# A change to a kernel

A Trainium2 kernel in Tile. Each change is traced through the code before it is run; then its result is given, and at the end why.

## The inputs

From the reference program:

~~~python
D_MODEL = 1024
BATCH = 1
SEQ = 1024
DEPTH = 2
DEC_BATCH = 8
DEC_SEQ = 1
PAST_LEN = 4096
PAGE_SIZE = 128
N_A_LAYERS = DEPTH // 2
N_B_LAYERS = DEPTH - N_A_LAYERS
EXPAND = 2
D_INNER = EXPAND * D_MODEL
A_HEAD = 64
A_HEADS = D_INNER // A_HEAD
DECAY_LORA = 64
ICLR_LORA = 64
VRES_LORA = 32
GN_EPS = A_HEAD * 1e-5
B_HEADS = 16
QK_NOPE = 128
QK_ROPE = 64
V_HEAD = D_INNER // B_HEADS
KV_LORA = 256
Q_LORA = 384
ROPE_THETA = 10000.0
Q_BLOCK = 128
NORM_EPS = 1e-6
ATTN_SCALE = (QK_NOPE + QK_ROPE) ** -0.5
kernel_name = 'yoco_rwkv7_mla_decoder_step'
F32 = jnp.float32
~~~

The reference program's inputs, by name, type and shape:

~~~text
x_prompt: float32 [1, 1024, 1024]
x_sample: float32 [8, 1, 1024]
state_wkv: float32 [1, 8, 32, 64, 64]
state_shift: float32 [1, 8, 1024]
cache_ckv: float32 [320, 128, 256]
cache_kpe: float32 [320, 128, 64]
page_table: int32 [8, 32]
a_norm_w: float32 [1, 1024]
a_mix: float32 [1, 6, 1024]
a_w_in: float32 [1, 4, 1024, 2048]
a_w0: float32 [1, 2048]
a_w1: float32 [1, 1024, 64]
a_w2: float32 [1, 64, 2048]
a_a0: float32 [1, 2048]
a_a1: float32 [1, 1024, 64]
a_a2: float32 [1, 64, 2048]
a_v0: float32 [0, 2048]
a_v1: float32 [0, 1024, 32]
a_v2: float32 [0, 32, 2048]
a_k_k: float32 [1, 2048]
a_k_a: float32 [1, 2048]
a_r_k: float32 [1, 32, 64]
a_lnx_w: float32 [1, 2048]
a_lnx_b: float32 [1, 2048]
a_w_out: float32 [1, 2048, 1024]
kv_in_norm_w: float32 [1024]
w_dkv: float32 [1024, 320]
kv_norm_w: float32 [256]
w_uk: float32 [256, 16, 128]
w_uv: float32 [256, 16, 128]
b_norm_w: float32 [1, 1024]
b_w_in: float32 [1, 1024, 2432]
b_q_norm_w: float32 [1, 384]
b_w_uq: float32 [1, 384, 3072]
b_w_out: float32 [1, 2048, 1024]
final_norm_w: float32 [1024]
~~~

## The kernel

This version passes the check below. Parts that the changes do not touch are left out, as marked.

~~~python
import math
from contextlib import ExitStack
import numpy as np
import concourse.bass as bass
import concourse.tile as tile
from concourse import mybir
from concourse.bass import ds, ts
from concourse._compat import with_exitstack
F32 = mybir.dt.float32
F32R = mybir.dt.float32r
BF16 = mybir.dt.bfloat16
I32 = mybir.dt.int32
AF = mybir.ActivationFunctionType
ALU = mybir.AluOpType
AX = mybir.AxisListType
PSUM = bass.MemoryType.PSUM
DRAM = bass.MemoryType.DRAM
P = 128
D = 1024
S = 1024
NB = 8
T = S + NB
DI = 2048
KT = D // P
KI = DI // P
H = 32
C = 32
NC = S // C
NQ = 344
# ... lines 30 to 47 left out
def tile_yoco(ctx, tc, A, O, dbg=None):
    nc = tc.nc
    V, G, ACT, PE, SY = nc.vector, nc.gpsimd, nc.scalar, nc.tensor, nc.sync
    def mm(out, lhsT, rhs, start, stop):
        PE.matmul(out, lhsT=lhsT, rhs=rhs, start=start, stop=stop)
    def mm3(out, lh, ll, rh, rl, first, last):
        mm(out, lh, rh, first, False)
        mm(out, lh, rl, False, False)
        mm(out, ll, rh, False, last)
    def hi(out, in_, eng=None):
        if eng is None:
            ACT.copy(out, in_)
        else:
            eng.tensor_copy(out, in_)
    def lo(out, in_, hi_, eng=None):
        (eng or V).tensor_tensor(out, in_, hi_.bitcast(F32), ALU.subtract)
# ... lines 64 to 66 left out
    xT_d = scr("xT_d", (KT, P, T))
    hT_d = scr("hT_d", (KT, P, T))
    rT_d = scr("rT_d", (KI, P, T))
    zT_d = scr("zT_d", (KI, P, T))
    ra_d = scr("ra_d", (KI, P, NC, 64))
    xz_d = scr("xz_d", (2, NC, 64, KI, P))
    v_d = scr("v_d", (2, S, 16, 64))
    vs_d = scr("vs_d", (NB, DI))
    oz_d = scr("oz_d", (KI, P, T))
    n_d = scr("n_d", (KI, 2, NC, C, C))
    u_d = scr("u_d", (8, P, C, C))
# ... lines 78 to 83 left out
    ident = ctab[:, C_ID:C_ID + 128]
# ... lines 85 to 103 left out
    cstA = ca.enter_context(tc.tile_pool(name="cstA", bufs=1))
    gC = cstA.tile([P, KI, NC], F32, name="gC")
    bon = cstA.tile([P, 8, H], F32, name="bon")
    osT = cstA.tile([P, KI, NB], F32, name="osT")
    rkb = cstA.tile([P, KI, 2], F32, name="rkb")
    SM = cstA.tile([P, 5, KI, NB], F32, name="SM")
    dxs = cstA.tile([P, KT, NB], F32, name="dxs")
    with tc.tile_pool(name="vl", bufs=1) as vl, tc.tile_pool(name="vp", bufs=1, space=PSUM) as vp:
# ... lines 112 to 133 left out
        pb = vp.tile([P, nB], F32, name="pb")
        PE.transpose(pb, rb, ident[:nB, :nB])
        V.tensor_copy(vecB, pb)
    def vA(name, t):
        i = v16.index(name) * 16 + t
        return vecA[:, i:i + 1]
    def vB(name, t):
        i = voff[name] + t
        return vecB[:, i:i + 1]
# ... lines 143 to 156 left out
    def merge(*gs):
        live = [[0.0, 1.0 / n, g] for g, n in gs]
        while live:
            x = min(live, key=lambda q: q[0])
            try:
                next(x[2])
                x[0] += x[1]
            except StopIteration:
                live.remove(x)
    def run(g):
        for _ in g:
            pass
    w_in = A["a_w_in"][0]
    def wcols(i, c0, n):
        return w_in[i][:, c0:c0 + n].rearrange("(k p) c -> p k c", p=P)
    def wsplit(pool, src, nk, n, nm, tag="w", bufs=2, rb=1, eng=None):
        raw = pool.tile([P, nk, n], F32, tag=tag + "r", name=nm + "r", bufs=rb)
        SY.dma_start(raw, src)
        a = pool.tile([P, nk, n], F32R, tag=tag + "h", name=nm + "h", bufs=bufs)
        b = pool.tile([P, nk, n], F32R, tag=tag + "l", name=nm + "l", bufs=bufs)
        hi(a, raw)
        lo(b, raw, a, eng or G)
        return a, b
    def phase_a():
        with ExitStack() as px:
            ps = px.enter_context(tc.tile_pool(name="psa", bufs=8, space=PSUM))
            def psum(name, tag="ps", bufs=None):
                return ps.tile([P, 512], F32, tag=tag, name=name, bufs=bufs)
            hx = px.enter_context(ExitStack())
            hp = hx.enter_context(tc.tile_pool(name="hp", bufs=1, side="right"))
# ... lines 187 to 189 left out
            lp = ax.enter_context(tc.tile_pool(name="lora", bufs=1))
            th = [lp.tile([P, T], F32R, name=f"th{i}") for i in range(2)]
            with tc.tile_pool(name="xin", bufs=1) as xp:
# ... lines 193 to 247 left out
            mp = ax.enter_context(tc.tile_pool(name="mixed", bufs=1))
            mh = [mp.tile([P, T], F32R, name=f"mh{k}") for k in range(KT)]
            ml = [mp.tile([P, T], F32R, name=f"ml{k}") for k in range(KT)]
            def make_mixed(mixt, i, again=False):
                for k in range(KT):
                    if again:
                        h_ = mixt.tile([P, T], F32, tag="h2", name=f"h2_{k}")
                        ACT.dma_start(h_, hT_d[k])
                        d_ = mixt.tile([P, T], F32, tag="d2", name=f"d2_{k}")
                        G.tensor_tensor(d_[:, 1:S], h_[:, 0:S - 1], h_[:, 1:S], ALU.subtract)
                        V.tensor_scalar(d_[:, 0:1], h_[:, 0:1], -1.0, None, ALU.mult)
                        V.tensor_copy(d_[:, S:T], dxs[:, k, :])
                    else:
                        h_, d_ = hT[k], dxT[k]
                    mf = mixt.tile([P, T], F32, tag="mf", name=f"mf{i}_{k}")
                    V.scalar_tensor_tensor(mf, d_, vB("a_mix", 8 * i + k), h_, ALU.mult, ALU.add)
                    hi(mh[k], mf)
                    lo(ml[k], mf, mh[k])
            nsl = [slice(n * NQ, (n + 1) * NQ) for n in range(3)]
            def proj(wh, wlo, cols, nm, kt_outer=False):
                out = [[psum(f"{nm}_{c}_{n}") for n in range(3)] for c in cols]
                items = [(i, n) for i in range(len(cols)) for n in range(3)]
                order = ([(k, i, n) for k in range(KT) for i, n in items] if kt_outer
                         else [(k, i, n) for i, n in items for k in range(KT)])
                for k, i, n in order:
                    c0 = cols[i]
                    mm3(out[i][n][:, :NQ], wh[:, k, c0:c0 + P], wlo[:, k, c0:c0 + P], mh[k][:, nsl[n]],
                        ml[k][:, nsl[n]], k == 0, k == KT - 1)
                return out
            with tc.tile_pool(name="w1p", bufs=1) as wp:
                w1 = wp.tile([P, KT, P], F32, name="w1")
# ... lines 279 to 283 left out
                        V.tensor_scalar(wm[:, k, ts(li, 64)], w1[:, k, ts(li, 64)], vB("a_mix", 8 * (4 + li) + k),
                                        None, ALU.mult)
# ... lines 286 to 292 left out
                acc = [psum(f"l{n}") for n in range(3)]
# ... lines 294 to 308 left out
            with tc.tile_pool(name="w2p", bufs=1) as wp, tc.tile_pool(name="mx2", bufs=2) as mixt:
                nxt = wsplit(wp, wcols(0, 0, 256), KT, 256, "wr0")
                make_mixed(mixt, 0)
                for cb in range(8):
                    wh, wlo = nxt
                    if cb < 7:
                        nxt = wsplit(wp, wcols(0, 256 * cb + 256, 256), KT, 256, f"wr{cb + 1}")
                    else:
                        nxt = wsplit(wp, wcols(2, 0, 256), KT, 256, "wv0")
                    ko = cb in (0, 7)
                    for j in range(1 if ko else 2):
                        for i, p3 in enumerate(proj(wh, wlo, [0, P] if ko else [j * P], f"r{cb}_{j}", ko)):
                            row = mixt.tile([P, T], F32, tag="mf", name=f"rr{cb}{i}{j}")
# ... lines 322 to 325 left out
                for cb in range(8):
                    wh, wlo = nxt
                    if cb < 7:
                        nxt = wsplit(wp, wcols(2, 256 * cb + 256, 256), KT, 256, f"wv{cb + 1}")
                    ko = cb in (0, 7)
# ... lines 331 to 341 left out
                    for tt, n in tts:
                        o_ = pv[tt // 2][:n, ts(tt % 2, 256)]
                        sl = slice(tt * P, tt * P + n)
                        vt = mixt.tile([P, 2, 2, 64], F32, tag="vt", name=f"vt{cb}_{tt}", bufs=4)
                        if tt < 8:
                            src = o_.rearrange("p (q s d) -> p s q d", q=2, s=2)
                            (V.tensor_copy if tt % 2 else ACT.copy)(vt[:n], src)
                            SY.dma_start(v_d[:, sl, 2 * cb:2 * cb + 2, :].rearrange("s t q d -> t s (q d)"),
                                         vt.rearrange("p s q d -> p s (q d)"))
                        else:
                            V.tensor_copy(vt[:n].rearrange("p s q d -> p (s q d)"), o_)
# ... lines 353 to 364 stand in the diff
                fl = lambda t_: t_.rearrange("p c t -> p (c t)")
                def kload(ct):
                    d = st[ct] = {}
                    d["w"] = wsplit(wp, wcols(1, P * ct, P), KT, P, f"wk{ct}")
                    raw = wp.tile([P, P], F32, tag="l2r", name=f"l2r{ct}", bufs=2)
                    SY.dma_start(raw[0:64], A["a_w2"][0][:, ts(ct, P)])
                    SY.dma_start(raw[64:128], A["a_a2"][0][:, ts(ct, P)])
                    s2 = [wp.tile([P, P], F32R, tag=f"l2h{i}", name=f"l2h{i}_{ct}", bufs=2) for i in range(2)]
                    l2 = wp.tile([P, P], F32R, tag="l2l", name=f"l2l{ct}", bufs=2)
# ... lines 374 to 379 left out
                    R = d["R"] = kp.tile([P, T], F32, tag="R", name=f"R{ct}")
                    SY.dma_start(R, rT_d[ct])
                def ua(ct):
                    d = st[ct]
                    d["TW"] = kp.tile([P, T], F32, tag="TW", name=f"TW{ct}")
                    d["TA"] = kp.tile([P, T], F32, tag="TA", name=f"TA{ct}", bufs=2)
                    for i, dst in enumerate((d["TW"], d["TA"])):
                        me = slice(64 * i, 64 * i + 64)
                        for n in range(3):
                            p_ = psum(f"u{i}_{ct}_{n}")
# ... lines 390 to 403 stand in the diff
                    for n in range(3):
# ... lines 405 to 445 stand in the diff
                    XS = kp.tile([P, NC, P], F32, tag="XS", name=f"XS{ct}")
                    nts = kp.tile([P, NC, C], F32, tag="nts", name=f"nts{ct}")
                    for g in range(4):
                        p_ = psum(f"sc{ct}_{g}")
                        p3 = p_.rearrange("p (q t) -> p q t", t=64)
                        for q in range(8):
                            c = 8 * g + q
                            mm(p3[64:128, q, :], BK[0:64, c, :], RA[0:64, c, :], True, True)
                            mm(p3[0:64, q, :], BK[64:128, c, :], RA[64:128, c, :], True, True)
                        cs = slice(8 * g, 8 * g + 8)
# ... lines 456 to 461 stand in the diff
                            PE.transpose(p_[:, ts(m, P)], BK[:, 8 * g + 2 * m:8 * g + 2 * m + 2, :], ident)
                        v4 = p_.rearrange("p (m s d) -> p m s d", m=4, s=2)
                        x4 = XS[:, 8 * g:8 * g + 8, 0:64].rearrange("p (m u) d -> p m u d", u=2)
                        for u in range(2):
# ... lines 466 to 540 stand in the diff
        V.tensor_reduce(m, y, AX.X, ALU.add)
        V.tensor_scalar(m, m, 1.0 / 64, None, ALU.mult)
        yield
        G.tensor_tensor(y, y, bc(m), ALU.subtract)
        yield
        yield
        ACT.activation(sq, y, AF.Square)
        yield
        V.tensor_reduce(rs, sq, AX.X, ALU.add)
        V.tensor_scalar(rs, rs, 1.0 / 64, GN_EPS, ALU.mult, ALU.add)
        yield
        ACT.activation(rs, rs, AF.Sqrt)
        yield
        V.reciprocal(rs, rs)
        V.tensor_tensor(y, y, bc(rs), ALU.mult)
        yield
    def sample_step(sp, psum):
        vs = sp.tile([P, 5, 2, 64], F32, name="vs")
# ... lines 559 to 562 left out
        vv = sp.tile([P, 2, 64], F32, name="vv")
        lw = sp.tile([P, P], F32, name="lw")
        rk = sp.tile([P, 2, 64], F32, name="rk")
        for q in range(16):
            rows = slice(8 * q, 8 * q + 8)
            SY.dma_start(vv[rows].rearrange("p a b -> p (a b)"), vs_d[:, ts(q, P)])
            ACT.dma_start(lw[rows], A["a_lnx_w"][0:1, ts(q, P)].to_broadcast([NB, P]))
            SY.dma_start(rk[rows].rearrange("p a b -> p (a b)"),
                         A["a_r_k"][:, 2 * q:2 * q + 2, :].rearrange("o h d -> o (h d)").to_broadcast([NB, P]))
        yield
# ... lines 573 to 589 stand in the diff
                G.tensor_tensor(st, st, bv(W_), ALU.mult)
# ... lines 591 to 597 stand in the diff
                G.tensor_tensor(tmp, bk(sa), bv(B_), ALU.mult)
                yield
# ... lines 600 to 610 stand in the diff
        t2 = sp.tile([P, 2, 64], F32, name="t2s")
        yield from group_norm(y, m, rs, t2, P)
        V.tensor_tensor(y, y, lw.rearrange("p (a b) -> p a b", a=2), ALU.mult)
        V.tensor_tensor(t2, vs[:, R_], vs[:, K_], ALU.mult)
        V.tensor_tensor(t2, t2, rk, ALU.mult)
        V.tensor_reduce(m, t2, AX.X, ALU.add)
        V.tensor_tensor(t2, vv, m.unsqueeze(2).to_broadcast([P, 2, 64]), ALU.mult)
        V.tensor_tensor(y, y, t2, ALU.add)
# ... lines 619 to 630 stand in the diff
            lnw = xp.tile([P, DI], F32, name="lnw")
            ACT.dma_start(lnw, A["a_lnx_w"].to_broadcast([P, DI]))
            for s_ in range(2):
                rows = slice(64 * s_, 64 * s_ + 64)
                for i in range(NX):
                    (V if i % 2 else G).tensor_copy(
                        XZ[s_][i][rows, :, 0:64],
                        ident[rows, 64 * s_:64 * s_ + 64].unsqueeze(1).to_broadcast([64, 16, 64]))
                V.memset(ST[s_][0], 0.0)
                V.memset(ST[s_][1], 0.0)
            def psum(tag, name, bufs):
                return ps.tile([P, 512], F32, tag=tag, name=name, bufs=bufs)
            Us = {}
            def load(c):
# ... lines 645 to 653 left out
                src = u_d.rearrange("q (j c) a t -> c j a q t", j=4)[c]
# ... lines 655 to 661 left out
            def step(c):
                B, ci = divmod(c, 4)
# ... lines 664 to 668 left out
                if ci == 0:
                    ys[B] = w2.tile([P, 16, 2, 64], F32, tag="y", name=f"y{B}")
# ... lines 671 to 674 left out
                for g in range(2):
                    rh = w2.tile([P, 4, 64], F32, tag=f"rh{g}", name=f"rhs{c}_{g}")
                    for h in range(16 * g, 16 * g + 16):
                        j, q, s_ = h % 4, h // 4, h % 2
# ... lines 679 to 682 left out
                for g in range(2):
                    for h in range(16 * g, 16 * g + 16):
                        j, q = h % 4, h // 4
                        mm(pa[ts(j, 32), q, :], U[ts(j, 32), q, :], rhs[g][ts(j, 32), q - 4 * g, :], True, True)
                    for j in range(4):
                        sl = slice(4 * g, 4 * g + 4)
                        t_ = cur[0][64:96] if j % 2 == 0 else cur[1][0:32]
                        d = t_.rearrange("p (q two) d -> p q two d", two=2)[:, sl, j // 2, :]
                        (V.tensor_copy if j % 2 else ACT.copy)(d, pa[ts(j, 32), sl, :])
# ... lines 692 to 698 stand in the diff
                        rows = slice(64 * s_, 64 * s_ + 64)
                        qs = slice(8 * g, 8 * g + 8)
                        V.tensor_tensor(nx[s_][rows, qs, :], y3[0:64],
# ... lines 702 to 761 stand in the diff
                dst = O[2][0, 0].rearrange("(q two s) v k -> s two v q k", two=2, s=2)[s_]
                for t_ in range(2):
                    SY.dma_start(dst[t_], so[ts(t_, 64)])
    def rstd_row(out, acc, n, pre="", newton=True):
# ... lines 766 to 772 stand in the diff
            w_ = A[wname][0]
            def ldw(oc):
                out = []
                for hf in range(2):
                    raw = wp.tile([P, 8, P], F32, tag="raw", name=f"{wname}r{oc}{hf}")
                    SY.dma_start(raw, w_[ts(hf, D), ts(oc, P)].rearrange("(k p) c -> p k c", p=P))
                    a = wp.tile([P, 8, P], F32R, tag=f"h{hf}", name=f"{wname}h{oc}{hf}", bufs=1)
                    b = wp.tile([P, 8, P], F32R, tag=f"l{hf}", name=f"{wname}l{oc}{hf}", bufs=1)
                    hi(a, raw)
                    lo(b, raw, a, G)
                    out.append((a, b))
                return out
# ... lines 785 to 790 stand in the diff
                if resid_d is not None:
                    SY.dma_start(x1T[:, oc, :], resid_d[oc])
                w2_ = ldw(oc)
                for n in range(3):
                    p_ = ps.tile([P, 512], F32, tag="ps", name=f"{wname}p{oc}{n}")
                    sl = slice(n * NQ, (n + 1) * NQ)
                    for k in range(KI):
                        a, b = w2_[k // 8]
                        mm3(p_[:, :NQ], a[:, k % 8], b[:, k % 8], oh[k][:, sl], ol[k][:, sl], k == 0, k == KI - 1)
                    V.tensor_tensor(x1T[:, oc, sl], p_[:, :NQ], x1T[:, oc, sl], ALU.add)
                sq = wp.tile([P, T], F32, tag="row", name=f"{wname}sq{oc}")
                ACT.activation(sq, x1T[:, oc, :], AF.Square)
                for n in range(3):
                    sl = slice(n * NQ, (n + 1) * NQ)
                    mm(acc[n][:, :NQ], ones, sq[:, sl], oc == 0, oc == KT - 1)
    def phase_b():
        with ExitStack() as px:
            sx = px.enter_context(tc.tile_pool(name="sx", bufs=1))
            xx = px.enter_context(ExitStack())
            xr = xx.enter_context(tc.tile_pool(name="xres", bufs=1, side="right"))
            x1T = xr.tile([P, KT, T], F32, name="x1T")
# ... lines 812 to 818 stand in the diff
                kc = xr2.tile([P, 2, T], F32R, name="kc")
                kl = xr2.tile([P, 2, T], F32R, name="kl")
                kph = xr2.tile([P, T], F32R, name="kph")
                kpl = xr2.tile([P, T], F32R, name="kpl")
                cks = sx.tile([P, 2, NB], F32, name="cks")
                kps = sx.tile([64, NB], F32, name="kps")
                ckn = sx.tile([NB, KVL], F32, name="ckn")
# ... lines 826 to 828 left out
                with ExitStack() as bx:
                    mp = bx.enter_context(tc.tile_pool(name="bm", bufs=1, side="right"))
                    wp = bx.enter_context(tc.tile_pool(name="bw", bufs=2, side="right"))
                    cx = bx.enter_context(ExitStack())
                    rp = cx.enter_context(tc.tile_pool(name="br", bufs=1, side="right"))
                    ps = bx.enter_context(tc.tile_pool(name="psb", bufs=8, space=PSUM))
                    def psum(name):
                        return ps.tile([P, 512], F32, tag="ps", name=name)
                    def split_x(rp, wn):
                        h_, l_ = [], []
                        for k in range(KT):
                            t_ = rp.tile([P, T], F32, tag="t", name=f"{wn}t{k}", bufs=2)
# ... lines 841 to 856 left out
                    def proj(wab, xh, xl, n_out, nm):
                        out = []
                        for n in range(3):
                            p_ = psum(f"{nm}_{n}")
                            sl = slice(n * NQ, (n + 1) * NQ)
                            for k in range(KT):
                                mm3(p_[:n_out, :NQ], wab[0][:, k, :n_out], wab[1][:, k, :n_out], xh[k][:, sl], xl[k][:, sl],
                                    k == 0, k == KT - 1)
                            out.append(p_)
                        return out
# ... lines 867 to 870 left out
                    for c in range(2):
                        p3 = proj(wload(A["w_dkv"], c * P, P, f"dkv{c}"), xh, xl, P, f"dkv{c}")
# ... lines 873 to 875 left out
                    p3 = proj(wload(A["w_dkv"], 2 * P, 64, "dkv2"), xh, xl, 64, "dkv2")
                    kp = rp.tile([64, T], F32, name="kp")
# ... lines 878 to 891 left out
                    acc = [psum(f"ca{n}") for n in range(3)]
# ... lines 893 to 924 left out
                    rp = bx.enter_context(tc.tile_pool(name="br2", bufs=1, side="right"))
# ... lines 926 to 958 left out
                with ExitStack() as bx:
                    wp = bx.enter_context(tc.tile_pool(name="aw", bufs=1))
                    hp = bx.enter_context(tc.tile_pool(name="ah", bufs=1))
# ... lines 962 to 970 left out
                    def psum(name):
                        return ps.tile([P, 512], F32, tag="ps", name=name, bufs=2)
# ... lines 973 to 1039 left out
                        vh = hp.tile([P, 8, 256], F32R, tag="vh", name=f"vh{hp_}")
# ... lines 1041 to 1097 left out
            xr = px.enter_context(tc.tile_pool(name="xres2", bufs=1, side="right"))
            x1T = xr.tile([P, KT, T], F32, name="x1Tb")
            RS = xr.tile([P, T], F32, name="RSb")
            with tc.tile_pool(name="psA5", bufs=1, space=PSUM) as pa, tc.tile_pool(name="psA6", bufs=5, space=PSUM) as pb:
# ... lines 1102 to 1104 left out
            with tc.tile_pool(name="fin", bufs=2) as fp, tc.tile_pool(name="psF", bufs=4, space=PSUM) as pf:
# ... lines 1106 to 1118 left out
            sp = px.enter_context(tc.tile_pool(name="sa", bufs=1))
            lp = px.enter_context(tc.tile_pool(name="sl", bufs=2))
# ... lines 1121 to 1163 left out
                acc = ps.tile([P, 512], F32, tag="acc", name=f"sacc{J}", bufs=2)
# ... lines 1165 to 1225 left out
                acc = ps.tile([P, 512], F32, tag="acc", name=f"oacc{b}", bufs=2)
# ... lines 1227 to 1229 left out
                    vh = lp.tile([P, 4, KVL], F32R, tag="vh", name=f"vh{b}{J}")
# ... lines 1231 to 1283 left out
    inv = (10000.0 ** (-np.arange(32) / 32.0)).astype(np.float32)
# ... lines 1285 to 1310 left out
~~~

## The check

Each version is built for the chip and then run in the instruction-level simulator with its race detector on. The run must end, and the outputs must be finite and agree with the reference within bounds. A version can fail by a data race, a semaphore race, a deadlock, NaN or inf, wrong values, a read of memory that it has not written, or a refusal by the build. The simulator fills memory that was never written with NaN and refuses most reads of bytes that still belong to an earlier tile. Tile gives a tile its slot at its first write; tiles of one tag take their slots in the order in which the code first writes them, while other ready work may be reordered; a deadlock over slots is found when the kernel is built.

## Change 1, to the kernel above

~~~diff
--- before.py
+++ after.py
@@ -353,12 +353,12 @@
                             SY.dma_start(vs_d[:, ts(cb, 256)], vt[:n].rearrange("p s q d -> p (s q d)"))
                 make_mixed(mixt, 1)
             hx.close()
+            ivp = px.enter_context(tc.tile_pool(name="ivp", bufs=1, side="right"))
             with tc.tile_pool(name="kp", bufs=1) as kp, tc.tile_pool(name="w3p", bufs=1) as wp:
                 Wp = kp.tile([P, NC, 33], F32, name="Wp")
                 Wi = kp.tile([P, NC, 33], F32, name="Wi")
-                E0 = kp.tile([P, NC, 33], F32, name="E0")
-                for t_ in (Wp, Wi, E0):
-                    V.memset(t_, 0.0)
+                E0 = kp.tile([P, NC, 33], BF16, name="E0")
+                V.memset(E0, 0.0)
                 V.memset(E0[:, :, 0:1], 1.0)
                 st = {}
                 c3 = lambda t_: t_[:, :S].rearrange("p (c t) -> p c t", t=C)
@@ -390,14 +390,28 @@
                             mm(p_[:, :NQ], d["s2"][i], th[i][:, nsl[n]], True, False)
                             mm(p_[:, :NQ], d["l2"][me], th[i][me, nsl[n]], False, True)
                             ACT.activation(dst[:, nsl[n]], p_[:, :NQ], AF.Tanh, bias=dv[:, i, ct:ct + 1], scale=0.5)
+                        yield
                 def kproj(ct):
                     d = st[ct]
                     K = d["K"] = kp.tile([P, T], F32, tag="K", name=f"K{ct}", bufs=2)
-                    p3 = proj(d["w"][0], d["w"][1], [0], f"k{ct}", ct in (0, KI - 1))[0]
-                    for n in range(3):
-                        ACT.copy(K[:, nsl[n]], p3[n][:, :NQ])
                     SQ = d["SQ"] = kp.tile([P, T], F32, tag="SQ", name=f"SQ{ct}")
-                    ACT.activation(SQ, K, AF.Square, scale=vA("a_k_k", ct))
+                    w = d["w"]
+                    if ct == 0:
+                        p3 = proj(w[0], w[1], [0], f"k{ct}", True)[0]
+                        for n in range(3):
+                            ACT.copy(K[:, nsl[n]], p3[n][:, :NQ])
+                            ACT.activation(SQ[:, nsl[n]], p3[n][:, :NQ], AF.Square, scale=vA("a_k_k", ct))
+                        yield
+                    else:
+                        for n in range(3):
+                            p_ = psum(f"k{ct}_{n}")
+                            for k in range(KT):
+                                mm3(p_[:, :NQ], w[0][:, k], w[1][:, k], mh[k][:, nsl[n]], ml[k][:, nsl[n]],
+                                    k == 0, k == KT - 1)
+                                if k % 4 == 3:
+                                    yield
+                            ACT.copy(K[:, nsl[n]], p_[:, :NQ])
+                            ACT.activation(SQ[:, nsl[n]], p_[:, :NQ], AF.Square, scale=vA("a_k_k", ct))
                 def norm(ct):
                     d = st[ct]
                     RN = d["RN"] = kp.tile([P, T], F32, tag="RN", name=f"RN{ct}")
@@ -405,41 +419,57 @@
                         p_ = psum(f"ss{ct}_{n}")
                         mm(p_[:, :NQ], blk, d["SQ"][:, nsl[n]], True, True)
                         V.tensor_scalar(RN[:, nsl[n]], p_[:, :NQ], 1e-24, None, ALU.max)
+                    yield
                     ACT.activation(RN, RN, AF.Ln)
                     ACT.activation(RN, RN, AF.Exp, scale=-0.5)
+                    yield
                 def decay(ct):
                     d = st[ct]
                     TW = d["TW"]
+                    for t_ in (Wp, Wi):
+                        V.memset(t_[:, :, 0:1], 0.0)
                     ACT.activation(Wp[:, :, 1:33], c3(TW), AF.Exp, bias=cneg, scale=-0.5 * CDEC)
                     ACT.activation(Wi[:, :, 1:33], c3(TW), AF.Exp, bias=cpos, scale=0.5 * CDEC)
                     ACT.activation(SM[:, 1, ct, :], TW[:, S:T], AF.Exp, bias=cneg, scale=-0.5 * CDEC)
-                    Gm = d["Gm"] = kp.tile([P, NC, 33], F32, tag="Gm", name=f"Gm{ct}")
-                    Gi = d["Gi"] = kp.tile([P, NC, 33], F32, tag="Gi", name=f"Gi{ct}")
-                    V.tensor_tensor_scan(fl(Gm), fl(Wp), fl(E0), 0.0, ALU.mult, ALU.add)
-                    V.tensor_tensor_scan(fl(Gi), fl(Wi), fl(E0), 0.0, ALU.mult, ALU.add)
-                    V.tensor_copy(gC[:, ct, :], Gm[:, :, 32])
-                def mid(ct):
+                    yield
+                    V.tensor_tensor_scan(fl(Wp), fl(Wp), fl(E0), 0.0, ALU.mult, ALU.add)
+                    V.tensor_tensor_scan(fl(Wi), fl(Wi), fl(E0), 0.0, ALU.mult, ALU.add)
+                    V.tensor_copy(gC[:, ct, :], Wp[:, :, 32])
+                    yield
+                def mid1(ct):
                     d = st[ct]
-                    K, RN, TA, R, Gm, Gi = (d[x] for x in ("K", "RN", "TA", "R", "Gm", "Gi"))
-                    KK = d["SQ"]
-                    GG = kp.tile([P, T], F32, tag="GG", name=f"GG{ct}")
+                    K, TA, R = (d[x] for x in ("K", "TA", "R"))
+                    GG = d["GG"] = kp.tile([P, T], F32, tag="GG", name=f"GG{ct}")
                     RA = d["RA"] = kp.tile([P, NC, 64], F32, tag="RA", name=f"RA{ct}")
                     BK = d["BK"] = kp.tile([P, NC, 64], F32, tag="BK", name=f"BK{ct}")
                     V.tensor_scalar(GG, TA, dv[:, 2, ct:ct + 1], dv[:, 3, ct:ct + 1], ALU.mult, ALU.add)
                     V.tensor_scalar(TA, TA, -0.5, -0.5, ALU.mult, ALU.add)
+                    yield
                     V.tensor_tensor(GG, GG, K, ALU.mult)
-                    V.tensor_tensor(BK[:, :, 32:64], c3(GG), Gi[:, :, 1:33], ALU.mult)
-                    V.tensor_tensor(RA[:, :, 0:32], c3(R), Gm[:, :, 1:33], ALU.mult)
+                    yield
+                    V.tensor_tensor(BK[:, :, 32:64], c3(GG), Wi[:, :, 1:33], ALU.mult)
+                    yield
+                    V.tensor_tensor(RA[:, :, 0:32], c3(R), Wp[:, :, 1:33], ALU.mult)
+                    yield
+                def mid2(ct):
+                    d = st[ct]
+                    K, RN, TA, R, GG, RA, BK = (d[x] for x in ("K", "RN", "TA", "R", "GG", "RA", "BK"))
+                    KK = RN
                     V.scalar_tensor_tensor(KK, K, vA("a_k_k", ct), RN, ALU.mult, ALU.mult)
+                    yield
+                    V.tensor_tensor(RA[:, :, 32:64], c3(KK), Wp[:, :, 0:32], ALU.mult)
+                    yield
                     V.tensor_tensor(TA, TA, KK, ALU.mult)
-                    V.tensor_tensor(RA[:, :, 32:64], c3(KK), Gm[:, :, 0:32], ALU.mult)
-                    V.tensor_tensor(BK[:, :, 0:32], c3(TA), Gi[:, :, 1:33], ALU.mult)
-                    V.tensor_copy(SM[:, 0, ct, :], R[:, S:T])
-                    V.tensor_copy(SM[:, 2, ct, :], KK[:, S:T])
-                    V.tensor_copy(SM[:, 3, ct, :], TA[:, S:T])
-                    V.tensor_copy(SM[:, 4, ct, :], GG[:, S:T])
+                    yield
+                    V.tensor_tensor(BK[:, :, 0:32], c3(TA), Wi[:, :, 1:33], ALU.mult)
+                    yield
+                    G.tensor_copy(SM[:, 0, ct, :], R[:, S:T])
+                    G.tensor_copy(SM[:, 2, ct, :], KK[:, S:T])
+                    G.tensor_copy(SM[:, 3, ct, :], TA[:, S:T])
+                    G.tensor_copy(SM[:, 4, ct, :], GG[:, S:T])
                     G.tensor_tensor(R, R, GG, ALU.mult)
                     SY.dma_start(ra_d[ct], RA)
+                    yield
                 def score(ct):
                     d = st.pop(ct)
                     RA, BK, RK = d["RA"], d["BK"], d["R"]
@@ -456,6 +486,10 @@
                         V.tensor_tensor(XS[:, cs, 64:128], p3, wmask.unsqueeze(1).to_broadcast([P, 8, 64]), ALU.mult)
                         ACT.copy(nts[64:96, cs, :], p3[64:96, :, 32:64])
                         ACT.copy(nts[0:32, cs, :], p3[0:32, :, 32:64])
+                        yield
+                    for s_ in range(2):
+                        r0 = 64 - 64 * s_
+                        SY.dma_start(n_d[ct, s_].rearrange("c s t -> s c t"), nts[r0:r0 + 32])
                     for g in range(4):
                         p_ = psum(f"tr{ct}_{g}")
                         for m in range(4):
@@ -466,75 +500,78 @@
                             src = slice(64 * u, 64 * u + 64)
                             ACT.copy(x4[64:128, :, u, :], v4[src, :, 0, :])
                             ACT.copy(x4[0:64, :, u, :], v4[src, :, 1, :])
+                        yield
                     for s_ in range(2):
                         r0 = 64 - 64 * s_
-                        SY.dma_start(n_d[ct, s_].rearrange("c s t -> s c t"), nts[r0:r0 + 32])
                         SY.dma_start(xz_d[s_][:, :, ct, :].rearrange("c r t -> r c t"), XS[r0:r0 + 64])
                     pb_ = psum(f"bo{ct}")
                     for i in range(8):
                         mm(pb_[:, 2 * i:2 * i + 2], RK[:, ts(i, P)], rkb[:, ct, :], True, True)
                     V.tensor_copy(bon[:, :, 2 * ct:2 * ct + 2], pb_[:, 0:16].rearrange("p (i s) -> p i s", s=2))
+                    yield
+                def chain(*gs):
+                    for g in gs:
+                        yield from g
+                def nothing():
+                    return
+                    yield
                 kload(0)
-                ua(0)
-                kproj(0)
-                decay(0)
+                run(ua(0))
+                run(kproj(0))
+                run(decay(0))
+                pend = nothing()
                 for ct in range(KI):
                     more = ct < KI - 1
                     if more:
                         kload(ct + 1)
-                        ua(ct + 1)
-                    norm(ct)
-                    if more:
-                        kproj(ct + 1)
-                    mid(ct)
-                    if more:
-                        decay(ct + 1)
-                    score(ct)
-            with tc.tile_pool(name="w4p", bufs=1) as wp, tc.tile_pool(name="mx4", bufs=1) as mixt, \
-                    tc.tile_pool(name="inv", bufs=2) as ip, tc.tile_pool(name="sp", bufs=1) as sp:
-                def zgen():
-                    nxt = wsplit(wp, wcols(3, 0, 256), KT, 256, "wz0", eng=V)
-                    make_mixed(mixt, 3, again=True)
-                    for cb in range(8):
-                        wh, wlo = nxt
-                        if cb < 7:
-                            nxt = wsplit(wp, wcols(3, 256 * cb + 256, 256), KT, 256, f"wz{cb + 1}", eng=V)
-                        ko = cb == 0
-                        for j in range(1 if ko else 2):
-                            for i, p3 in enumerate(proj(wh, wlo, [0, P] if ko else [j * P], f"z{cb}_{j}", ko)):
-                                row = mixt.tile([P, T], F32, tag="zrow", name=f"zz{cb}{i}{j}", bufs=2)
-                                for n in range(3):
-                                    ACT.activation(row[:, nsl[n]], p3[n][:, :NQ], AF.Silu)
-                                ACT.dma_start(zT_d[2 * cb + (i if ko else j)], row)
-                            yield
-                merge((zgen(), 15), (inverse(ip), 130), (sample_step(sp, psum), 50))
-    def inverse(ip):
-        for q in range(0, 8, 2):
-            ns, xs_, tms = [], [], []
-            for u in range(2):
-                N_ = ip.tile([P, C, C], F32, tag="N", name=f"N{q + u}")
-                SY.dma_start(N_.rearrange("p a b -> p (a b)"),
-                             n_d[2 * (q + u):2 * (q + u) + 2].rearrange("k s c a b -> (k s c) (a b)"))
-                X_ = ip.tile([P, C, C], F32, tag="X", name=f"X{q + u}")
-                xf = X_.rearrange("p a b -> p (a b)")
-                V.memset(xf, 0.0)
-                V.memset(xf[:, 0:1024:33], 1.0)
-                ns.append(N_)
-                xs_.append(X_)
-                tms.append(ip.tile([P, C * C // 4], F32, tag="Xt", name=f"Xt{q + u}"))
+                    if ct >= 2 and ct % 2 == 0:
+                        pend = inverse(ivp, (ct - 2) // 2)
+                    def body(ct=ct, more=more):
+                        if more:
+                            yield from ua(ct + 1)
+                        yield from norm(ct)
+                        if more:
+                            yield from interleave(kproj(ct + 1), 6, chain(mid1(ct), mid2(ct)), 9)
+                            yield from decay(ct + 1)
+                        else:
+                            yield from chain(mid1(ct), mid2(ct))
+                        yield from score(ct)
+                    n = 0
+                    for _ in body():
+                        n += 1
+                        if n % 2 == 0:
+                            next(pend, None)
+                    if ct % 2 == 1:
+                        run(pend)
+                run(inverse(ivp, 7))
+    def interleave(g1, n1, g2, n2):
+        live = [[0.0, 1.0 / n1, g1], [0.0, 1.0 / n2, g2]]
+        while live:
+            x = min(live, key=lambda q: q[0])
+            try:
+                next(x[2])
+                x[0] += x[1]
+                yield
+            except StopIteration:
+                live.remove(x)
+    def inverse(ip, q):
+        N_ = ip.tile([P, C, C], F32, tag="N", name=f"N{q}")
+        SY.dma_start(N_.rearrange("p a b -> p (a b)"),
+                     n_d[2 * q:2 * q + 2].rearrange("k s c a b -> (k s c) (a b)"))
+        X_ = ip.tile([P, C, C], F32, tag="X", name=f"X{q}")
+        xf = X_.rearrange("p a b -> p (a b)")
+        G.memset(xf, 0.0)
+        G.memset(xf[:, 0:1024:33], 1.0)
+        tm = ip.tile([P, C * C // 4], F32, tag="Xt", name=f"Xt{q}")
+        yield
+        for s_ in range(C - 1):
+            a, b = s_ + 1, C - 1 - s_
+            t3 = tm[:, :a * b].rearrange("p (a b) -> p a b", b=b)
+            V.tensor_tensor(t3, N_[:, s_:s_ + 1, s_ + 1:].to_broadcast([P, a, b]),
+                            X_[:, 0:a, s_:s_ + 1].to_broadcast([P, a, b]), ALU.mult)
+            V.tensor_tensor(X_[:, 0:a, s_ + 1:], X_[:, 0:a, s_ + 1:], t3, ALU.add)
             yield
-            for s_ in range(C - 1):
-                a, b = s_ + 1, C - 1 - s_
-                for N_, X_, tm in zip(ns, xs_, tms):
-                    t3 = tm[:, :a * b].rearrange("p (a b) -> p a b", b=b)
-                    V.tensor_tensor(t3, N_[:, s_:s_ + 1, s_ + 1:].to_broadcast([P, a, b]),
-                                    X_[:, 0:a, s_:s_ + 1].to_broadcast([P, a, b]), ALU.mult)
-                for N_, X_, tm in zip(ns, xs_, tms):
-                    t3 = tm[:, :a * b].rearrange("p (a b) -> p a b", b=b)
-                    V.tensor_tensor(X_[:, 0:a, s_ + 1:], X_[:, 0:a, s_ + 1:], t3, ALU.add)
-                yield
-            for u in range(2):
-                SY.dma_start(u_d[q + u], xs_[u])
+        SY.dma_start(u_d[q], X_)
     def group_norm(y, m, rs, sq, n):
         g = y.shape[1]
         bc = lambda t_: t_.unsqueeze(2).to_broadcast([n, g, 64])
@@ -573,17 +610,17 @@
         y = sp.tile([P, 2, 64], F32, name="ys")
         R_, W_, KK_, B_, K_ = range(5)
         for j in range(2):
-            for vh in range(2):
-                st = sp.tile([P, 32, 64], F32, tag="st", name=f"S{j}{vh}")
-                tmp = sp.tile([P, 32, 64], F32, tag="tm", name=f"tm{j}{vh}")
-                tm2 = sp.tile([P, 32, 64], F32, tag="tm2", name=f"tn{j}{vh}")
-                sa = sp.tile([P, 32], F32, tag="sa", name=f"sa{j}{vh}")
+            for vh in range(4):
+                st = sp.tile([P, 16, 64], F32, tag="st", name=f"S{j}{vh}")
+                tmp = sp.tile([P, 16, 64], F32, tag="tm", name=f"tm{j}{vh}")
+                tm2 = sp.tile([P, 16, 64], F32, tag="tm2", name=f"tn{j}{vh}")
+                sa = sp.tile([P, 16], F32, tag="sa", name=f"sa{j}{vh}")
                 src = A["state_wkv"][0]
                 for q in range(16):
                     SY.dma_start(st[8 * q:8 * q + 8].rearrange("p v k -> p (v k)"),
-                                 src[:, 2 * q + j, 32 * vh:32 * vh + 32, :].rearrange("b v k -> b (v k)"))
-                bv = lambda i: vs[:, i, j, :].unsqueeze(1).to_broadcast([P, 32, 64])
-                bk = lambda t_: t_.unsqueeze(2).to_broadcast([P, 32, 64])
+                                 src[:, 2 * q + j, 16 * vh:16 * vh + 16, :].rearrange("b v k -> b (v k)"))
+                bv = lambda i: vs[:, i, j, :].unsqueeze(1).to_broadcast([P, 16, 64])
+                bk = lambda t_: t_.unsqueeze(2).to_broadcast([P, 16, 64])
                 yield
                 G.tensor_tensor(tmp, st, bv(KK_), ALU.mult)
                 yield
@@ -591,7 +628,7 @@
                 yield
                 V.tensor_reduce(sa, tmp, AX.X, ALU.add)
                 yield
-                G.tensor_tensor(tm2, bk(vv[:, j, 32 * vh:32 * vh + 32]), bv(K_), ALU.mult)
+                G.tensor_tensor(tm2, bk(vv[:, j, 16 * vh:16 * vh + 16]), bv(K_), ALU.mult)
                 yield
                 G.tensor_tensor(st, st, tm2, ALU.add)
                 yield
@@ -600,11 +637,11 @@
                 G.tensor_tensor(st, st, tmp, ALU.add)
                 yield
                 for q in range(16):
-                    SY.dma_start(O[6][0][:, 2 * q + j, 32 * vh:32 * vh + 32, :].rearrange("b v k -> b (v k)"),
+                    SY.dma_start(O[6][0][:, 2 * q + j, 16 * vh:16 * vh + 16, :].rearrange("b v k -> b (v k)"),
                                  st[8 * q:8 * q + 8].rearrange("p v k -> p (v k)"))
                 G.tensor_tensor(tm2, st, bv(R_), ALU.mult)
                 yield
-                V.tensor_reduce(y[:, j, 32 * vh:32 * vh + 32], tm2, AX.X, ALU.add)
+                V.tensor_reduce(y[:, j, 16 * vh:16 * vh + 16], tm2, AX.X, ALU.add)
                 yield
         m = sp.tile([P, 2], F32, name="ms")
         rs = sp.tile([P, 2], F32, name="rss")
@@ -619,12 +656,14 @@
         p_ = psum("sto")
         PE.transpose(p_[:, :P], y.rearrange("p a b -> p (a b)"), ident)
         V.tensor_copy(osT.rearrange("p a b -> p (a b)"), p_[:, :P])
-    NX = 4
+    NX = 3
     def phase_r():
         with ExitStack() as px:
             xp = px.enter_context(tc.tile_pool(name="xz", bufs=1))
             w2 = px.enter_context(tc.tile_pool(name="r2", bufs=2))
             w1 = px.enter_context(tc.tile_pool(name="r1", bufs=1))
+            zp = px.enter_context(tc.tile_pool(name="zp", bufs=1))
+            sp = px.enter_context(tc.tile_pool(name="spl", bufs=1))
             ps = px.enter_context(tc.tile_pool(name="psr", bufs=1, space=PSUM))
             XZ = [[xp.tile([P, 16, P], F32, name=f"xz{s_}_{i}") for i in range(NX)] for s_ in range(2)]
             ST = [[xp.tile([P, 16, 64], F32, name=f"st{s_}_{i}") for i in range(2)] for s_ in range(2)]
@@ -692,7 +731,7 @@
                     yield
                 for g in range(2):
                     for s_ in range(2):
-                        y3 = psum("sy", f"sy{c}_{g}{s_}", 4).rearrange("p (q d) -> p q d", d=64)
+                        y3 = psum("sy", f"sy{c}_{g}{s_}", 3).rearrange("p (q d) -> p q d", d=64)
                         for q in range(8):
                             a = 8 * g + q
                             mm(y3[0:96, q, :], X2[s_][:, a, 0:96], cur[s_][:, a, :], True, True)
@@ -702,60 +741,115 @@
                                         gC[rows, qs, c:c + 1].to_broadcast([64, 8, 64]), ALU.mult)
                         ACT.copy(y[ts(ci, 32), qs, s_, :], y3[64:96])
                         yield
+            HZ = T // 2
+            QZ = HZ // 2
+            def zgen():
+                for hf in range(2):
+                    c0 = HZ * hf
+                    zh, zl = [], []
+                    for k in range(KT):
+                        h_ = zp.tile([P, HZ + 1], F32, tag="h2", name=f"h2_{hf}{k}")
+                        if hf == 0:
+                            V.memset(h_[:, 0:1], 0.0)
+                            SY.dma_start(h_[:, 1:], hT_d[k][:, 0:HZ])
+                        else:
+                            SY.dma_start(h_, hT_d[k][:, HZ - 1:T])
+                        d_ = zp.tile([P, HZ], F32, tag="d2", name=f"d2_{hf}{k}")
+                        V.tensor_tensor(d_, h_[:, 0:HZ], h_[:, 1:], ALU.subtract)
+                        if hf:
+                            V.tensor_copy(d_[:, HZ - NB:], dxs[:, k, :])
+                        V.scalar_tensor_tensor(d_, d_, vB("a_mix", 24 + k), h_[:, 1:], ALU.mult, ALU.add)
+                        a = zp.tile([P, HZ], F32R, tag=f"zh{k}", name=f"zh{hf}{k}")
+                        b = zp.tile([P, HZ], F32R, tag=f"zl{k}", name=f"zl{hf}{k}")
+                        hi(a, d_)
+                        lo(b, d_, a)
+                        zh.append(a)
+                        zl.append(b)
+                        if hf:
+                            yield
+                    if hf == 0:
+                        nxt = wsplit(zp, wcols(3, 0, P), KT, P, "wz0_0", eng=V)
+                    for ct in range(KI):
+                        wh, wlo = nxt
+                        if hf == 0 or ct < KI - 1:
+                            nxt = wsplit(zp, wcols(3, P * ((ct + 1) % KI), P), KT, P, f"wz{hf}_{ct + 1}", eng=V)
+                        row = zp.tile([P, HZ], F32, tag="zrow", name=f"zrow{hf}_{ct}", bufs=2)
+                        for n in range(2):
+                            p_ = psum("z", f"z{hf}_{ct}_{n}", 2)
+                            sl = ts(n, QZ)
+                            for k in range(KT):
+                                mm3(p_[:, :QZ], wh[:, k], wlo[:, k], zh[k][:, sl], zl[k][:, sl], k == 0, k == KT - 1)
+                                if k % 4 == 3:
+                                    yield
+                            ACT.activation(row[:, sl], p_[:, :QZ], AF.Silu)
+                        SY.dma_start(zT_d[ct][:, c0:c0 + HZ], row)
             def out_block(B):
                 y = ys.pop(B)
-                vb = w1.tile([P, 16, 2, 64], F32, tag="vb", name=f"vb{B}")
-                for s_ in range(2):
-                    SY.dma_start(vb[:, :, s_], v_d[s_, ts(B, P)])
-                zb = w1.tile([P, 16, P], F32, tag="zb", name=f"zb{B}")
-                SY.dma_start(zb, zT_d[:, :, ts(B, P)].rearrange("a p t -> p a t"))
-                m = w2.tile([P, 32], F32, tag="m", name=f"m{B}")
-                rs = w2.tile([P, 32], F32, tag="rs", name=f"rs{B}")
-                sq = w1.tile([P, 32, 64], F32, tag="sq", name=f"sq{B}")
-                v3 = vb.rearrange("p q s d -> p (q s) d")
-                yield from group_norm(y.rearrange("p q s d -> p (q s) d"), m, rs, sq, P)
-                yf = y.rearrange("p q s d -> p (q s d)")
-                G.tensor_tensor(v3, v3, bon[:, B, :].unsqueeze(2).to_broadcast([P, H, 64]), ALU.mult)
-                yield
-                G.tensor_tensor(yf, yf, lnw, ALU.mult)
-                yield
-                yield
-                V.tensor_tensor(y, y, vb, ALU.add)
-                yield
-                oz = sq.rearrange("p a b -> p (a b)").rearrange("p (a b) -> p a b", b=P)
-                for g in range(4):
-                    p_ = psum("tr", f"ot{B}_{g}", 2)
-                    for q in range(4):
-                        PE.transpose(p_[:, ts(q, P)], yf[:, ts(4 * g + q, P)], ident)
-                    for q in range(4):
-                        a = 4 * g + q
-                        V.scalar_tensor_tensor(oz[:, a, :], p_[:, ts(q, P)], vA("a_lnx_b", a), zb[:, a, :],
-                                               ALU.add, ALU.mult)
-                    yield
-                SY.dma_start(oz_d[:, :, ts(B, P)].rearrange("a p t -> p a t"), oz)
+                for hf in range(2):
+                    ps8 = slice(8 * hf, 8 * hf + 8)
+                    vb = w1.tile([P, 8, 2, 64], F32, tag="vb", name=f"vb{B}{hf}")
+                    for s_ in range(2):
+                        SY.dma_start(vb[:, :, s_], v_d[s_, ts(B, P), ps8, :])
+                    m = w2.tile([P, 16], F32, tag="m", name=f"m{B}{hf}")
+                    rs = w2.tile([P, 16], F32, tag="rs", name=f"rs{B}{hf}")
+                    sq = w1.tile([P, 16, 64], F32, tag="sq", name=f"sq{B}{hf}")
+                    v3 = vb.rearrange("p q s d -> p (q s) d")
+                    y3 = y[:, ps8].rearrange("p q s d -> p (q s) d")
+                    yf = y[:, ps8].rearrange("p q s d -> p (q s d)")
+                    yield from group_norm(y3, m, rs, sq, P)
+                    G.tensor_tensor(v3, v3, bon[:, B, ts(hf, 16)].unsqueeze(2).to_broadcast([P, 16, 64]), ALU.mult)
+                    yield
+                    G.tensor_tensor(yf, yf, lnw[:, ts(hf, 1024)], ALU.mult)
+                    yield
+                    yield
+                    V.tensor_tensor(y[:, ps8], y[:, ps8], vb, ALU.add)
+                    yield
+                    oz = sq.rearrange("p a b -> p (a b)").rearrange("p (a b) -> p a b", b=P)
+                    for g in range(2):
+                        p_ = psum("tr", f"ot{B}_{hf}{g}", 1)
+                        for q in range(4):
+                            PE.transpose(p_[:, ts(q, P)], yf[:, ts(4 * g + q, P)], ident)
+                        for q in range(4):
+                            a = 8 * hf + 4 * g + q
+                            ACT.activation(oz[:, 4 * g + q, :], p_[:, ts(q, P)], AF.Identity, bias=vA("a_lnx_b", a))
+                        yield
+                    SY.dma_start(oz_d[8 * hf:8 * hf + 8, :, ts(B, P)].rearrange("a p t -> p a t"), oz)
             loadv(0)
             for c in range(NX - 1):
                 load(c)
-            zs = w1.tile([P, KI, NB], F32, tag="zs", name="zs")
-            ACT.dma_start(zs, zT_d[:, :, S:T].rearrange("a p t -> p a t"))
-            for a in range(KI):
-                V.scalar_tensor_tensor(osT[:, a, :], osT[:, a, :], vA("a_lnx_b", a), zs[:, a, :], ALU.add, ALU.mult)
-            ACT.dma_start(oz_d[:, :, S:T].rearrange("a p t -> p a t"), osT)
-            def steps(B):
+            def sgen():
+                yield from sample_step(sp, lambda n: psum("tr", n, 1))
+                for a in range(KI):
+                    V.tensor_scalar(osT[:, a, :], osT[:, a, :], vA("a_lnx_b", a), None, ALU.add)
+                SY.dma_start(oz_d[:, :, S:T].rearrange("a p t -> p a t"), osT)
+            def rblock(B):
                 for c in range(4 * B, 4 * B + 4):
                     loadv(c + 1)
                     load(c + NX - 1)
                     yield from step(c)
+            def take(g, n):
+                for _ in range(n):
+                    if next(g, self_end) is self_end:
+                        return
+                    yield
+            self_end = object()
+            sg = sgen()
+            zg = zgen()
+            for _ in range(24):
+                next(zg)
             for B in range(8):
+                gs = [(rblock(B), 32), (take(zg, 17), 17)]
+                gs.append((take(sg, 22), 22))
                 if B:
-                    merge((steps(B), 32), (out_block(B - 1), 20))
-                else:
-                    run(steps(B))
+                    gs.append((out_block(B - 1), 28))
+                merge(*gs)
+            run(zg)
+            run(sg)
             run(out_block(7))
             for s_ in range(2):
                 rows = slice(64 * s_, 64 * s_ + 64)
                 so = w1.tile([P, 8, 64], F32, tag="so", name=f"so{s_}")
-                p_ = psum("sy", f"fin{s_}", 4)
+                p_ = psum("sy", f"fin{s_}", 3)
                 for q in range(8):
                     PE.transpose(p_[:, ts(q, 64)], ST[s_][0][rows, 2 * q:2 * q + 2, :], ident[rows, rows])
                 V.tensor_copy(so.rearrange("p a b -> p (a b)"), p_)
@@ -766,7 +860,7 @@
         for i in range(3):
             ACT.activation(out[:, i * NQ:(i + 1) * NQ], acc[i][:, :NQ], AF.Ln, bias=epsc, scale=1.0 / n)
         ACT.activation(out, out, AF.Exp, scale=-0.5)
-    def out_proj(src_d, wname, x1T, acc, ps, resid_d=None):
+    def out_proj(src_d, wname, x1T, acc, ps, resid_d=None, gate_d=None):
         with tc.tile_pool(name=wname + "o", bufs=1) as op, tc.tile_pool(name=wname + "w", bufs=2) as wp:
             oh = [op.tile([P, T], F32R, name=f"{wname}oh{k}") for k in range(KI)]
             ol = [op.tile([P, T], F32R, name=f"{wname}ol{k}") for k in range(KI)]
@@ -785,6 +879,10 @@
             for k in range(KI):
                 row = wp.tile([P, T], F32, tag="row", name=f"{wname}row{k}")
                 ACT.dma_start(row, src_d[k])
+                if gate_d is not None:
+                    zrow = wp.tile([P, T], F32, tag="zrow", name=f"{wname}z{k}", bufs=1)
+                    SY.dma_start(zrow, gate_d[k])
+                    V.tensor_tensor(row, row, zrow, ALU.mult)
                 hi(oh[k], row)
                 lo(ol[k], row, oh[k])
             for oc in range(KT):
@@ -812,7 +910,7 @@
             RS = xr.tile([P, T], F32, name="RS")
             with tc.tile_pool(name="psA3", bufs=1, space=PSUM) as pa, tc.tile_pool(name="psA4", bufs=5, space=PSUM) as pb:
                 acc = [pa.tile([P, 512], F32, name=f"acc{i}") for i in range(3)]
-                out_proj(oz_d, "a_w_out", x1T, acc, pb, xT_d)
+                out_proj(oz_d, "a_w_out", x1T, acc, pb, xT_d, zT_d)
                 rstd_row(RS, acc, D)
             with ExitStack() as ax:
                 xr2 = ax.enter_context(tc.tile_pool(name="xr2", bufs=1))
~~~

### Trace

1. Inventory, in diff order.
 - Phase A pools: `ivp` (right side, bufs=1, tags N/X/Xt); `E0` becomes BF16; the `Wp`/`Wi` setup memsets go.
 - `ua`, `kproj`, `norm`, `decay`, `mid1`, `mid2`, `score` become generators. `Gm`/`Gi` vanish, with the scans in place in `Wp`/`Wi`. `KK` moves from SQ to RN.
 - Driver loop: `body`, `interleave`, `pend`; `inverse(ip, q)` handles one q.
 - `sample_step`: 16-row pieces, four per j.
 - Phase R: `NX = 3`, new pools `zp`/`spl`, `zgen` by halves, tag z (2 banks), sy 3, tr 1, `out_block` by halves, `sgen`.
 - `out_proj`: `gate_d`, tag zrow.

2. `decay`. Does column 0 restart each chunk after an in-place scan? The scan leaves 1.0 in column 0, and `V.memset(t_[:, :, 0:1], 0.0)` runs at each ct before the next scan. State at column 0 is 0·previous + 1 = 1. Columns 1:33 are rewritten by both Exp activations. In ct 0 all 33 columns are therefore written before the read. BF16 holds 0 and 1 exactly; the Vector engine converts inputs to fp32, and the output stays F32. Output and first input have identical addresses, so each element is read before it is replaced.

3. Are `Wp`/`Wi` overwritten while still needed? `body(ct)` emits `interleave(kproj(ct + 1), 6, chain(mid1(ct), mid2(ct)), 9)` and then `yield from decay(ct + 1)`. The last reader is `V.tensor_tensor(BK[:, :, 0:32], c3(TA), Wi[:, :, 1:33]...)` in mid2, which precedes it. `score` takes only RA, BK and R in the printed lines. `gC` reads `Wp[:, :, 32]` after the scan.

4. SQ and RN, one slot each. `kproj(ct+1)` writes SQ after `norm(ct)` read SQ(ct). RN(ct) doubles as KK, with its last readers the SM copies in mid2(ct); RN(ct+1) is first written in the next body. K and TA have two slots: K(ct+1) coexists with K(ct), and K(ct-1) has finished. TW(ct+1) follows `decay(ct)` from the previous body. GG, RA and BK of ct+1 are first written after `score(ct)`.

5. R has one slot if no bufs argument intervenes, and `kload(ct+1)` loads it before `score(ct)` uses R(ct). Is this a slot cycle? The load waits for R(ct)'s release; that release needs mid and score of ct, which need K, RN, GG, Wp and PSUM, none behind R(ct+1) in tag order. The SY DMAs in score do not release R. Other ready work can pass, so no circle forms.

6. `kproj` arithmetic. Three slices of 344 give 1032 = T, so SQ and K are full. Accumulation opens at k==0 and closes at k==7 in one bank, and the interleaved mids use no PSUM. Each `psum` is its own bank; eight slots cover norm's three, ua's and kproj's tiles. `w[0][:, k]` is [128,128].

7. `inverse`. ct=2 gives q=0, reading n_d[0:2], emitted by score(0) and score(1). ct=4 gives q=1; ct=14 gives q=6. Yields per middle body: 2+2+15+2+9 = 30, hence 15 `next(pend)` calls; `if ct % 2 == 1: run(pend)` completes the remainder. `run(inverse(ivp, 7))` follows score(15). All eight u_d entries are written before phase R. Temporary size: a·b peaks at 16·16 = 256 = C*C//4.

8. Phase A space: `ivp` adds 4096+4096+1024 = 9216 B; removed are 8448 B (Gm, Gi) and 2112 B of E0. Net is smaller. `ivp` opens on the right after `hx.close()`.

9. `zgen`, HZ=516, QZ=258. hf=0: `h_[:,0]` is 0 and `h_[:,1:]` is tokens 0..515, so d[0] = -h[0]. hf=1: columns 515..1031 make 517 = HZ+1; the last 8 of d come from `dxs`, and S:T sits at 508..515 of the half. Mix index 24+k equals 8*3+k. Weights: in hf=0, ct=15 loads column block 0 under `wz0_16`, and hf=1 starts with it; its last load is block 15. Two h/l slots hold current and next. zh/zl of hf=1 wait for hf=0's matmuls, all earlier in code.

10. Yields of `zgen`: 64 in hf 0, 8+64 in hf 1, 136 total. Setup takes 24, then 17 per block; 112 remain, and seven blocks supply 119. `take` handles the end through `next(g, self_end)`, and `self_end` is bound before the first `take` starts. `sg` gets 22×8, then `run(sg)`.

11. PSUM in phase R, of the tags that change: formerly sy 4 + tr 2 = 6, now sy 3 + z 2 + tr 1 = 6. Can the single tr slot lock? `out_block` transposes and reads with ACT before its yield; `sto` is transposed and copied without one. Lines 559 to 562 are left out. The z tile spans yields but only one is open. Distinct live tiles have distinct banks.

12. `NX = 3`: loads 0 and 1 are preloaded, and step c is preceded by `load(c + 2)`, reusing the slot of c-1. The modulo line in `load` is left out; the identity initialisation loops over `range(NX)`.

13. `out_block` halves: `v_d[s_, ts(B, P), ps8, :]` is [128,8,64], matching `vb[:, :, s_]`. `bon` slice `ts(hf, 16)` matches heads 2q+s. oz has 8·128 = 1024 = sq's 16·64. Output is now (y+b) only, osT likewise, and out_proj multiplies by `zrow`. So (y+b)·z is unchanged: both halves of zT_d are written in phase R before phase B reads. The multiply is on V, SBUF operands.

14. `sample_step`: four pieces of 16 cover 64 rows in st, vv, y and the output. SM and vs_d are complete after phase A; osT is written before `oz_d[:, :, S:T]`.

15. Space in phase R, bytes: XZ 49152, ST 16384, lnw 8192, y 16384, rh 4096, vb 4096, sq 4096, so 2048, m/rs about 256, zp 61764, spl about 17500, cstA 6528: about 190500 of about 212800. Constants and U tiles are partly left out, about 22 KB spare.

16. Space in the first `out_proj`: oh/ol 132096, x1T 33024, RS 4128, raw 8192, h/l 16384, row 8256, zrow 4128: 206208 B. That leaves about 6600 B for constants and any `sx` reservation. Ident takes 512. If `cstA` (6528 B) were still open, it would not fit; the separate stack `ca` suggests closure, but that line is left out. The total cannot be formed.

17. Weighing: no printed line gives an ordering fault, wrong index or unwritten read. The riskiest new access is the in-place scan over `Wp`/`Wi`, closed by the per-ct memset and by `decay(ct + 1)` following mid2. The residual risk is a space refusal in out_proj or phase R. The forecast is a pass.

Verdict before the run: it passes the check (chance of passing: 77 in 100).

### Result

The version passed the check.

## Why change 1 passed

A near version produced NaN or inf:

~~~text
NonfiniteError: u_d_67 has 1024 nan elements, 12.5%
~~~

From that version to this one:

~~~diff
--- before.py
+++ after.py
@@ -525,9 +525,6 @@
                     if more:
                         kload(ct + 1)
-                    front = [ua(ct + 1)] if more else []
-                    inv = inverse(ivp, (ct - 2) // 2) if ct >= 2 and ct % 2 == 0 else None
-                    if inv is not None:
-                        pend = inv
-                    half = (x for x in [0])
+                    if ct >= 2 and ct % 2 == 0:
+                        pend = inverse(ivp, (ct - 2) // 2)
                     def body(ct=ct, more=more):
                         if more:
@@ -547,4 +544,5 @@
                     if ct % 2 == 1:
                         run(pend)
+                run(inverse(ivp, 7))
     def interleave(g1, n1, g2, n2):
         live = [[0.0, 1.0 / n1, g1], [0.0, 1.0 / n2, g2]]
@@ -770,6 +768,10 @@
                         if hf:
                             yield
+                    if hf == 0:
+                        nxt = wsplit(zp, wcols(3, 0, P), KT, P, "wz0_0", eng=V)
                     for ct in range(KI):
-                        wh, wlo = wsplit(zp, wcols(3, P * ct, P), KT, P, f"wz{hf}_{ct}", eng=V)
+                        wh, wlo = nxt
+                        if hf == 0 or ct < KI - 1:
+                            nxt = wsplit(zp, wcols(3, P * ((ct + 1) % KI), P), KT, P, f"wz{hf}_{ct + 1}", eng=V)
                         row = zp.tile([P, HZ], F32, tag="zrow", name=f"zrow{hf}_{ct}", bufs=2)
                         for n in range(2):
~~~

The place most easily broken is the coverage of `u_d`. The loop starts inverses only under `if ct >= 2 and ct % 2 == 0`, with index `(ct - 2) // 2`. Thus ct = 2, 4, ..., 14 gives q = 0 to 6. Index 7 reads `n_d[14:16]`, which `score(14)` and `score(15)` write, so it cannot start at the head of any trip, where the loop creates its inverses. The new line `run(inverse(ivp, 7))` after the loop supplies it.

The near version lacked that line. Phase R reads `u_d.rearrange("q (j c) a t -> c j a q t", j=4)[c]`. For one j this view holds 32·8·32 = 8192 elements, and q = 7 contributes 32·32 = 1024, exactly the message's "1024 nan elements, 12.5%". That the read is split per j is an inference from the count, since the issuing lines are left out. The rule is the stated check: memory never written holds NaN.

The other differing lines do not explain this: `front` and `half` were unused, `inv` gave `pend` the same generator, and the weight prefetch does not touch `u_d`.

On a chip. No chip run of this version is shown, and a pass in the simulator leaves that open.

The trace in hindsight. Step 7 decided it: it enumerated q = 0 to 6 inside the loop, added `run(inverse(ivp, 7))` after `score(15)`, and concluded that all eight entries are written. The counts hold on recount: 30 yields per middle body, 136 in `zgen`, 61764 B in `zp`, 206208 B in `out_proj`. Step 5 left R's slot count conditional, although R's printed line has no `bufs` argument and `kp` has `bufs=1`, so it is one slot; steps 11 and 12 lacked lines of `sample_step` and `load`, and steps 15 and 16 could not form full totals. The pass settles for this version the open doubts on space and on a slot cycle.

To carry over. When a loop that produced all entries is folded into another loop with a lag, list the indices it starts and check that the last one, whose inputs only the final trips write, is run after the loop.
